# A change to a kernel

A Trainium2 kernel in raw Bass. Each change is traced through the code before it is run; then its result is given, and at the end why.

## The inputs

From the reference program:

~~~python
D_MODEL = 2048
BATCH = 1
SEQ = 256
DEPTH = 1
MEM_LEN = 256
LRU_WIDTH = 2048
LRU_BLOCKS = 16
LRU_BLOCK_DIM = LRU_WIDTH // LRU_BLOCKS
CONV_WIDTH = 4
LRU_C = 8.0
DIFF_HEADS = 8
DIFF_HEAD_DIM = 128
DIFF_V_DIM = 2 * DIFF_HEAD_DIM
DIFF_QK_WIDTH = DIFF_HEADS * 2 * DIFF_HEAD_DIM
DIFF_WIDTH = DIFF_HEADS * DIFF_V_DIM
ROT_DIM = DIFF_HEAD_DIM // 4
ROPE_THETA = 500000.0
Q_BLOCK = 128
MEM_HEADS = 4
MEM_HEAD_DIM = 384
MEM_WIDTH = MEM_HEADS * MEM_HEAD_DIM
N_BRANCHES = 3
PEER_HEADS = 8
N_KEYS = 128
N_EXPERTS = N_KEYS * N_KEYS
PEER_TOPK = 16
PEER_KEY_DIM = 256
PEER_SUBKEY_DIM = PEER_KEY_DIM // 2
PEER_TOKEN_BLOCK = 128
DEEPNORM_ALPHA = (2 * DEPTH) ** 0.25
DEEPNORM_BETA = (8 * DEPTH) ** -0.25
LN_EPS = 1e-5
IN_SPLITS = (LRU_WIDTH, LRU_WIDTH, DIFF_QK_WIDTH, DIFF_QK_WIDTH, DIFF_WIDTH, MEM_WIDTH, N_BRANCHES * D_MODEL)
IN_WIDTH = sum(IN_SPLITS)
kernel_name = "hybrid_rglru_diffattn_memxattn_peer"
~~~

The reference program's inputs, by name, type and shape:

~~~text
x: float32 [1, 256, 2048]
mem: float32 [1, 256, 2048]
positions: int32 [1, 256]
w_in: float32 [1, 2048, 17920]
b_gate: float32 [1, 6144]
conv_w: float32 [1, 4, 2048]
conv_b: float32 [1, 2048]
lru_w_a: float32 [1, 2, 16, 128, 128]
lru_b_a: float32 [1, 2, 2048]
lru_w_i: float32 [1, 2, 16, 128, 128]
lru_b_i: float32 [1, 2, 2048]
lru_lambda: float32 [1, 2, 2048]
diff_lambda: float32 [1, 4, 128]
diff_subln: float32 [1, 256]
w_mem_kv: float32 [1, 2048, 3072]
w_branch_lru: float32 [1, 2048, 2048]
w_branch_diff: float32 [1, 2048, 2048]
w_branch_mem: float32 [1, 1536, 2048]
w_out: float32 [1, 2048, 2048]
ln1_g: float32 [1, 2048]
ln1_b: float32 [1, 2048]
peer_w_q: float32 [1, 2048, 2048]
peer_sub_keys: float32 [1, 8, 2, 128, 128]
peer_u: float32 [1, 16384, 2048]
peer_v: float32 [1, 16384, 2048]
ln2_g: float32 [1, 2048]
ln2_b: float32 [1, 2048]
~~~

## The kernel

This version passes the check below. Parts that the changes do not touch are left out, as marked.

~~~python
import math
from contextlib import ExitStack
import concourse.bass as bass
from concourse import mybir
f32, f32r, i32, u32 = mybir.dt.float32, mybir.dt.float32r, mybir.dt.int32, mybir.dt.uint32
ALU = mybir.AluOpType
ACT = mybir.ActivationFunctionType
AX = mybir.AxisListType
ds = bass.ds
P = 128
D = 2048
TOK = 256
NT = TOK // P
KT = D // P
BLK = 128
WIDE = 512
KQ = 4
UNIT = KT * BLK
HALF = UNIT // 2
MEM = 256
MEM_HEADS, MEM_DIM = 4, 384
MEM_W = MEM_HEADS * MEM_DIM
MB = MEM_W // P
# ... lines 24 to 27 left out
QSCALE, MSCALE = HD ** -0.5, MEM_DIM ** -0.5
# ... lines 29 to 31 left out
PH, NK, TOPK = 8, 128, 16
GROUPS, GC = 4, 32
# ... lines 34 to 43 left out
M_MQ = M_LRU + 2 * KT
M_MEM = M_MQ + MB - 2
M_MK = M_MQ + MB + 2
M_MV = M_MK + MB
# ... lines 48 to 50 left out
M_MD = M_MM + 2 * KT
M_OUT = M_MD + 2 * KT
# ... lines 53 to 55 left out
def layer(nc, x, mem, pos, w_in, b_gate, conv_w, conv_b, lru_w_a, lru_b_a, lru_w_i, lru_b_i, lru_lambda,
# ... lines 57 to 59 left out
    with ctx:
        def sb(name, shape, dt=f32, stack=ctx):
            return stack.enter_context(nc.sbuf_tensor(name, shape, dt))
        def sem(name):
            return ctx.enter_context(nc.semaphore(name))
        raw = [sb(f"raw{s}", [P, UNIT]) for s in range(2)]
        hi = [sb(f"hi{s}", [P, UNIT], f32r) for s in range(2)]
        lo = [sb(f"lo{s}", [P, UNIT], f32r) for s in range(2)]
# ... lines 68 to 71 left out
        mom = sb("mom", [P, 4, 2])
        nmom = sb("nmom", [P, 2])
        rowsum = sb("rowsum", [P, NT, 4])
        base = ExitStack()
        A = ExitStack()
# ... lines 77 to 98 left out
        M = ExitStack()
        mv = sb("mv", [P, 2, MEM_W], f32, M)
# ... lines 101 to 110 left out
        xh = sb("xh", [P, KT, TOK], f32r, A)
        xl = sb("xl", [P, KT, TOK], f32r, A)
        Z1 = ExitStack()
        memh = sb("memh", [P, KT, MEM], f32r, Z1)
        meml = sb("meml", [P, KT, MEM], f32r, Z1)
# ... lines 116 to 151 left out
        rstd = sb("rstd", [P, 4], f32, A)
        A.close()
        B = ExitStack()
        hbuf = sb("hbuf", [P, GC, TOK], f32, B)
        gbuf = sb("gbuf", [P, GC, TOK], f32, B)
        acc = sb("acc", [P, NT, D], f32, B)
        res = sb("res", [P, NT, D], f32, B)
# ... lines 159 to 179 left out
        skT = sb("skT", [P, 2 * PH, NK], f32, B1)
# ... lines 181 to 194 left out
        ps = [ctx.enter_context(nc.psum_tensor(f"ps{b}", [P, 512], f32)) for b in range(8)]
        psU, psT, psS = ps[0:2], ps[2:6], ps[6:8]
        raw_in = [sem("raw_in0"), sem("raw_in1")]
        hi_made = sem("hi_made")
        lo_made = sem("lo_made")
        units_done = sem("units_done")
        turned = sem("turned")
        bank_read = [sem("bank_read0"), sem("bank_read1")]
        tok_read = sem("tok_read")
        consts = sem("consts")
        small_in = sem("small_in")
        vec_turned, vec_ready, set_dve, set_act = sem("vec_turned"), sem("vec_ready"), sem("set_dve"), sem("set_act")
        lru_in, lru_mm, gates_read, xc_kept, in_made = (sem(n) for n in ("lru_in", "lru_mm", "gates_read", "xc_kept", "in_made"))
        exponents, gelu_kept = sem("exponents"), sem("gelu_kept")
        dec_squared, scanned, summed = sem("dec_squared"), sem("scanned"), sem("summed")
        xc_made, decays, w_made, root_made = sem("xc_made"), sem("decays"), sem("w_made"), sem("root_made")
        br_made, br_hi, br_lo = sem("br_made"), sem("br_hi"), sem("br_lo")
        kv_made = sem("kv_made")
        staged = sem("staged")
        mscore, mmax, mexp, mprob, mturned, mpT, mpv, mhi, mlo = (sem("mem_" + n) for n in (
            "score", "max", "exp", "prob", "turned", "probT", "pv", "hi", "lo"))
        gate_made, merge_made, mg_hi, mg_lo = sem("gate_made"), sem("merge_made"), sem("mg_hi"), sem("mg_lo")
        qk_made, rotated, score, smax, sexp, attn, aturned, atT, pv, sqsum, onorm, oturned, ohi, olo, srt = (
# ... lines 218 to 224 stand in the diff
        best_made, best_exp, pick_made, pick_turned, pickT_made, split_gate = (
            sem(n) for n in ("best_made", "best_exp", "pick_made", "pick_turned", "pickT_made", "split_gate"))
        hit_made, hit_keys = sem("hit_made"), sem("hit_keys")
        i2_staged, one2_made, one1_made, gate_mm, gate_read = (
            sem(n) for n in ("i2_staged", "one2_made", "one1_made", "gate_mm", "gate_read"))
        h_made, w_ready, w_hi, w_lo, acc_read = sem("h_made"), sem("w_ready"), sem("w_hi"), sem("w_lo"), sem("acc_read")
        sum_made, res_scaled, res_added = sem("sum_made"), sem("res_scaled"), sem("res_added")
        out_done = sem("out_done")
        passed = sem("passed")
        dve_link, act_link = sem("dve_link"), sem("act_link")
        def settle(eng):
            eng.sem_inc(passed, 1)
        class Link:
            def __init__(self, eng, s):
                self.eng, self.sem, self.n, self.off = eng, s, 0, 0
            def __call__(self, ins):
                ins.then_inc(self.sem, 1)
                self.n += 1
                self.eng.wait_ge(self.sem, self.off + self.n)
            def mark(self, ins):
                ins.then_inc(self.sem, 1)
                self.n += 1
            def wait(self, n):
                self.eng.wait_ge(self.sem, self.off + n)
            def loop(self, count, per, first=0):
                return _Loop(self, count, per, first)
        class _Loop:
            def __init__(self, link, count, per, first):
                self.link, self.count, self.per, self.first = link, count, per, first
# ... lines 254 to 277 left out
        def _(sp_):
# ... lines 279 to 326 left out
            for g in range(GROUPS):
                for n, tab in enumerate((u_v, v_v)):
                    m0 = M_EXP + (2 * g + n) * GC
                    with sp_.Fori(0, GC // 2) as i:
                        for s in range(2):
                            load(m0 + 2 * i + s, s, raw[s][:, :],
                                 tab[:, ds(g * GC + 2 * i + s, 1), :].rearrange("p a d -> p (a d)"))
            sp_.wait_ge(w_ready, GROUPS * GC)
            for n, v in enumerate((ln2_g, ln2_b)):
# ... lines 336 to 344 stand in the diff
                for s_ in sems:
                    pool.sem_inc(s_, n)
            pool.memset(ident[:, :], 0.0).then_inc(consts, 1)
# ... lines 348 to 373 left out
            def lru_finish(q):
                pool.wait_ge(scanned, q + 1)
                pool.tensor_tensor(hst[:, :, 0, :], hst[:, :, 0, :], hst[:, :, 1, :], ALU.add).then_inc(summed, 1)
# ... lines 377 to 380 left out
                pool.tensor_tensor(brl[:, ds(2 * q, 2), :], hst[:, :, 0, :], brh[:, ds(2 * q, 2), :].bitcast(f32),
                                   ALU.subtract).then_inc(summed, 1)
# ... lines 383 to 410 left out
            with pool.Fori(0, MEM_HEADS) as h:
                pool.wait_ge(kv_made, MB + MEM_W // WIDE + MB)
                pool.wait_ge(mpv, h + FREE)
                pool.tensor_copy(mqs[:, :, :], mq[:, ds(h * MC, MC), :]).then_inc(staged, 1)
                pool.tensor_copy(mvs[:, :, :], mv[:, :, ds(h * MEM_DIM, MEM_DIM)]).then_inc(staged, 1)
# ... lines 416 to 426 stand in the diff
            pool.iota(iota16[:, :], [[1, TOPK]], base=0, channel_multiplier=0,
                      allow_small_or_imprecise_dtypes=True).then_inc(consts, 1)
            pool.wait_ge(consts, n + 4)
            with pool.Fori(0, PH) as h:
# ... lines 431 to 442 left out
            with pool.Fori(0, (GROUPS - 1) * STEPS // 2) as n:
                for b in range(2):
                    one_hot2(2 * n + STEPS // 2 + b, b, 2 * n + STEPS + b)
            pool.tensor_scalar(res[:, :, :], res[:, :, :], ALPHA, None, ALU.mult).then_inc(res_scaled, 1)
            pool.wait_ge(acc_read, 8 * (GROUPS - 1))
            pool.wait_ge(res_scaled, 1)
            pool.tensor_tensor(acc[:, :, :], acc[:, :, :], res[:, :, :], ALU.add).then_inc(res_added, 1)
# ... lines 450 to 462 stand in the diff
                        act.wait_ge(units_done, 2 * m - 3 + b // 2)
                    act.wait_ge(turned, j * 4 + (b + 1))
                    act.activation(hi[s][:, b * 512:(b + 1) * 512], psT[b][:, :], ACT.Copy).then_inc(hi_made, 1)
            def result(m, b):
                act.wait_ge(units_done, 2 * m + 2)
            def take_rows(r, m, dst, t):
                for b in range(4):
                    act.wait_ge(turned, 4 * r + b + 1)
                    act.activation(dst[:, 4 * b:4 * b + 4, t * P:(t + 1) * P],
                                   psT[b][:, :].rearrange("p (k c) -> p k c", c=P), ACT.Copy).then_inc(hi_made, 1)
# ... lines 473 to 475 left out
            def setup_vectors():
                act.wait_ge(vec_turned, 1)
                act.activation(vec[:, :, :].rearrange("p a b -> p (a b)")[:, 0:P + 98], psS[0][:, 0:P + 98], ACT.Copy).then_inc(set_act, 1)
                act.activation(ifc[:, :], psS[1][0:ROT, 0:1], ACT.Copy).then_inc(set_act, 1)
            def setup_exp():
                act.wait_ge(set_dve, 1)
                act.activation(spt[:, 1, :], spt[:, 0, :], ACT.Exp, scale=-1.0).then_inc(set_act, 1)
# ... lines 483 to 500 left out
            def lru_decays(q):
                act.wait_ge(gates_read, q + 1 + FREE)
                for d in range(2):
                    for b in range(2):
                        last = act.activation(dec[:, b, d, :], t_r[:, b, d, :], ACT.Exp, bias=nsp[:, ds(2 * q + b + 16 * d, 1)],
                                              scale=nsp[:, ds(2 * q + b + 16 * d, 1)])
                last.then_inc(decays, 1)
                for d in range(2):
                    for b in range(2):
                        last = act.activation(t_r[:, b, d, :], t_r[:, b, d, :], ACT.Tanh, bias=sp[:, ds(2 * q + b + 16 * d, 1)],
                                              scale=sp[:, ds(2 * q + b + 16 * d, 1)])
# ... lines 512 to 543 left out
            def take_block(m, dst, n, s, b):
                result(m, s)
                act.activation(dst[:, ds(n, 1), :].rearrange("p a t -> p (a t)"), psU[b][:, 0:TOK],
                               ACT.Copy).then_inc(bank_read[b], 1)
# ... lines 548 to 561 left out
            with act.Fori(2, MB // 2 - 2) as i:
                m = M_MQ + 2 * i
                for s in range(2):
                    split(m + 1 + s, 1 - s)
                    take_block(m + s, mq, 2 * i + s, s, s)
# ... lines 567 to 578 stand in the diff
                m = M_MK + 2 * i
                for s in range(2):
                    split(m + 1 + s, 1 - s)
                    take_block(m + s, mk, 2 * i + s, s, s)
            with act.Fori(0, MEM_W // WIDE) as g:
                for j in range(4):
                    split(M_MV + 4 * g + j + 1, (j + 1) % 2)
            def gate(m, col):
                result(m, 0)
                act.activation(gt[:, :], psU[0][:, 0:TOK], ACT.Sigmoid, bias=vec[:, 0, ds(col + 80, 1)]).then_inc(bank_read[0], 1)
            with act.Fori(0, MEM_HEADS) as h:
                for k in range(4):
# ... lines 591 to 595 left out
                    if k == 0:
                        act.wait_ge(mmax, h + 1)
                        for t in range(NT):
                            last = act.activation(pm[:, t, :], psS[t][:, 0:MEM], ACT.Exp, bias=nmx[:, t:t + 1],
                                                  scale=MSCALE, accum_out=zs[:, t:t + 1])
                        last.then_inc(mexp, 1)
                    if k == 2:
                        act.wait_ge(mturned, h + 1)
                        act.activation(pmT[:, :, :].rearrange("p a t -> p (a t)"), psT[2][:, :], ACT.Copy).then_inc(mpT, 1)
                    if k == 3:
                        act.wait_ge(mpv, h + 1 + FREE)
                        for c in range(MC):
                            act.activation(brmh[:, ds(h * MC + c, 1), :].rearrange("p a t -> p (a t)"),
                                           psT[(0, 1, 3)[c]][:, 0:TOK], ACT.Copy).then_inc(mhi, 1)
            def softmax_exp(p, hh):
                act.wait_ge(smax, 2 * p + hh + 1)
                for t in range(NT):
                    for j in range(2):
                        c = 4 * hh + 2 * t + j
                        last = act.activation(ex[:, hh, t, j, :], (psS, psT[2:4])[hh][t][:, j * TOK:(j + 1) * TOK], ACT.Exp,
                                              bias=nmx[:, c:c + 1], scale=QSCALE, accum_out=zs[:, c:c + 1])
                last.then_inc(sexp, 1)
            def take_turned_attn(p, hh):
                act.wait_ge(aturned, 2 * p + hh + 1)
                act.activation(at[:, hh, :, :].rearrange("p a t -> p (a t)"), psS[hh][:, :], ACT.Copy).then_inc(atT, 1)
            def head_norm(p):
# ... lines 622 to 628 left out
                act.activation(rstd[:, :], ssq[:, :], ACT.Sqrt).then_inc(sqsum, 1)
            def take_heads(p):
                for hh in range(2):
                    act.wait_ge(oturned, 2 * p + hh + 1)
                    for c in range(2):
                        act.activation(brh[:, ds(4 * p + 2 * hh + c, 1), :].rearrange("p a t -> p (a t)"),
                                       psS[hh][:, c * TOK:(c + 1) * TOK], ACT.Copy, scale=vec[:, 1, 98 + c:99 + c]).then_inc(ohi, 1)
            def attention(p, before=None):
                m = M_D + 12 * p
                for j in range(8):
# ... lines 639 to 641 left out
                    if j == 1 and before is not None:
                        head_norm(before)
                    if j == 4 and before is not None:
                        take_heads(before)
                    if j == 7:
                        softmax_exp(p, 0)
                    result(m + j, j % 2)
# ... lines 649 to 657 stand in the diff
            with act.Fori(1, HEADS // 2) as p:
                attention(p, before=p - 1)
            def merge(i, base_m, col, n0):
                m = base_m + 2 * i
                split(m + 1, 1, MB if n0 == 1 else KT)
# ... lines 663 to 665 left out
                if n0 == 2:
                    act.wait_ge(merge_made, n0 * KT + i + 1 + FREE)
                    act.activation(mh[:, ds(i, 1), :].rearrange("p a t -> p (a t)"),
                                   merged[:, ds(i, 1), :].rearrange("p a t -> p (a t)"), ACT.Copy).then_inc(mg_hi, 1)
# ... lines 670 to 673 left out
            with act.Fori(2, KT) as i:
                merge(i, M_MM, 32, 1)
            with act.Fori(0, KT) as i:
                merge(i, M_MD, 16, 2)
# ... lines 678 to 695 stand in the diff
                    act.activation(x1h[:, 4 * b:4 * b + 4, t * P:(t + 1) * P],
                                   psT[b][:, :].rearrange("p (k c) -> p k c", c=P), ACT.Copy).then_inc(x1_hi, 1)
            def query(h, m, j):
                act.wait_ge(key_score, 2 * h + j - 1 + FREE2)
                result(m + j, j)
                act.activation(qT[:, j, :], psU[j][:, 0:TOK], ACT.Copy).then_inc(bank_read[j], 1)
            with act.Fori(0, PH - 1) as h:
# ... lines 703 to 715 left out
            def split_w(m, s, n):
                act.wait_ge(w_ready, n + 1)
                act.wait_ge(units_done, 2 * m - 2)
                act.activation(wh[s][:, :], wt[:, :], ACT.Copy).then_inc(w_hi, 1)
# ... lines 720 to 724 left out
            for g in range(GROUPS):
# ... lines 726 to 741 left out
                else:
# ... lines 743 to 745 left out
                    act.activation(pickT[:, 0:2, :].rearrange("p a t -> p (a t)"), psS[1][:, :], ACT.Copy).then_inc(pickT_made, 1)
                    act.activation(pickT[:, 2, :], psS[0][:, 0:TOK], ACT.Copy).then_inc(pickT_made, 1)
                    act.wait_ge(pickT_made, 2)
                    act.activation(gate2[:, 0, :], pickT[:, 2, :], ACT.Copy).then_inc(split_gate, 1)
# ... lines 750 to 753 left out
                def vpair(i, last=False):
# ... lines 755 to 760 left out
                    elif g + 1 < GROUPS:
                        split_turned(m + 2, 0, ju + GC)
                with act.Fori(0, GC // 2 - 1) as i:
                    vpair(i)
                vpair(GC // 2 - 1, last=True)
            norm_act(1, gbuf[:, 16:24, :].rearrange("p a b -> p (a b)"))
# ... lines 767 to 777 stand in the diff
                    h = slice(b * 512, (b + 1) * 512)
                    dve.tensor_tensor(lo[s][:, h], psT[b][:, :], hi[s][:, h].bitcast(f32), ALU.subtract).then_inc(lo_made, 1)
            def split_rows(m, hi_, lo_, t):
                for b in range(4):
                    dve.wait_ge(hi_made, (m + PRE) * 4 + b + 1)
                    w = (slice(None), slice(4 * b, 4 * b + 4), slice(t * P, (t + 1) * P))
                    dve.tensor_tensor(lo_[w], psT[b][:, :].rearrange("p (k c) -> p k c", c=P), hi_[w].bitcast(f32),
                                      ALU.subtract).then_inc(lo_made, 1)
            for t in range(NT):
                split_rows(t - PRE, xh, xl, t)
            split(0, 0)
            def setup_sums():
# ... lines 790 to 794 left out
                dve.tensor_reduce(lsum[:, :], lp[:, 0:4:2, :], AX.X, ALU.add).then_inc(set_dve, 1)
# ... lines 796 to 901 left out
            def wide(m, split_, n, take):
                for j in range(4):
                    split_(m + j + 1, (j + 1) % 2)
                dve.wait_ge(units_done, 2 * m + 8)
                take()
            with dve.Fori(2, MB // 2 - 2) as i:
                for s in range(2):
                    split(M_MQ + 2 * i + s + 1, 1 - s)
# ... lines 910 to 925 stand in the diff
            dve.wait_ge(bank_read[0], KT + MB + FREE)
            dve.tensor_copy(mx[:, 0:1], nsp[:, 0:1]).then_inc(kv_made, MB + MEM_W // WIDE + MB)
            with link.loop(MEM_HEADS, 1) as h:
                for k in range(4):
                    m = M_MA + 8 * h + 2 * k
                    split(m + 1, 1)
                    if k == 0:
                        dve.wait_ge(mscore, h + 1)
                        for t in range(NT):
                            last = dve.tensor_reduce(mx[:, t:t + 1], psS[t][:, 0:MEM], AX.X, ALU.max)
# ... lines 936 to 945 left out
                    dve.wait_ge(units_done, 2 * m + 4)
                    dve.wait_ge(bank_read[0], KT + MB + 4 * h + k + 1 + FREE)
                    dve.tensor_tensor(merged[:, ds(4 * h + k, 1), :].rearrange("p a t -> p (a t)"), psU[1][:, 0:TOK],
                                      gt[:, :], ALU.mult).then_inc(merge_made, 1)
                    if k == 3:
                        for c in range(MC):
                            dve.wait_ge(mhi, MC * h + c + 1)
                            w = (slice(None), ds(h * MC + c, 1), slice(None))
                            dve.tensor_tensor(brml[w].rearrange("p a t -> p (a t)"), psT[(0, 1, 3)[c]][:, 0:TOK],
                                              brmh[w].rearrange("p a t -> p (a t)").bitcast(f32), ALU.subtract).then_inc(mlo, 1)
            def rotary(p, hh):
                dve.wait_ge(bank_read[1], KT + MB + 4 * p + 2 * hh + 2 + FREE)
                dve.wait_ge(bank_read[0], KT + MB + KT + 4 * p + 2 * hh + 2 + FREE)
# ... lines 959 to 988 left out
            def head_norm(p):
                dve.wait_ge(sqsum, 2 * p + 1)
                dve.tensor_scalar(ssq[:, :], ssq[:, :], 1.0 / VD, EPS, ALU.mult, ALU.add).then_inc(srt, 1)
                dve.wait_ge(sqsum, 2 * p + 2)
                dve.reciprocal(rstd[:, :], rstd[:, :]).then_inc(srt, 1)
# ... lines 994 to 999 left out
            def take_heads(p):
                for hh in range(2):
                    dve.wait_ge(ohi, 4 * p + 2 * hh + 2)
                    for c in range(2):
                        w = (slice(None), ds(4 * p + 2 * hh + c, 1), slice(None))
                        dve.scalar_tensor_tensor(brl[w].rearrange("p a t -> p (a t)"), psS[hh][:, c * TOK:(c + 1) * TOK],
                                                 vec[:, 1, 98 + c:99 + c], brh[w].rearrange("p a t -> p (a t)").bitcast(f32),
                                                 ALU.mult, ALU.subtract).then_inc(olo, 1)
            def attention(p, before=None):
                m = M_D + 12 * p
                for j in range(7):
                    split(m + j + 1, (j + 1) % 2)
                    if j == 1 and before is not None:
                        head_norm(before)
                    if j == 4:
                        rotary(p, 0)
                        if before is not None:
                            take_heads(before)
                softmax_max(p, 0)
                split(m + 8, 0)
                attn_weights(p, 0)
# ... lines 1021 to 1029 stand in the diff
                    last = dve.tensor_copy(vv[:, t, :], psT[t][:, :])
                last.then_inc(tok_read, 1)
            attention(0)
            with link.loop(HEADS // 2 - 1, 14, first=1) as p:
                attention(p, before=p - 1)
            def merge(i, base_m, n0, between=lambda: None):
                m = base_m + 2 * i
                split(m + 1, 1, MB if n0 == 1 else KT)
                split(m + 2, 0)
                between()
                dve.wait_ge(units_done, 2 * m + 4)
                dve.wait_ge(bank_read[0], n0 * KT + MB + KT + 4 * 4 + i + 1 + FREE)
                link(dve.tensor_tensor(pt[:, :], psU[1][:, 0:TOK], gt[:, :], ALU.mult))
                mg = merged[:, ds(i, 1), :].rearrange("p a t -> p (a t)")
                dve.tensor_tensor(mg, mg, pt[:, :], ALU.add).then_inc(merge_made, 1)
                if n0 == 2:
                    dve.wait_ge(mg_hi, i + 1)
                    w = (slice(None), ds(i, 1), slice(None))
                    dve.tensor_tensor(ml[w].rearrange("p a t -> p (a t)"), mg,
                                      mh[w].rearrange("p a t -> p (a t)").bitcast(f32), ALU.subtract).then_inc(mg_lo, 1)
            merge(0, M_MM, 1, lambda: head_norm(HEADS // 2 - 1))
            merge(1, M_MM, 1)
            take_heads(HEADS // 2 - 1)
            with link.loop(KT - 2, 1, first=2) as i:
                merge(i, M_MM, 1)
            with link.loop(KT, 1) as i:
                merge(i, M_MD, 2)
            dve.wait_ge(res_in, 16 * NT)
            with dve.Fori(0, D // WIDE // 2) as g2:
                for k in range(2):
                    g = 2 * g2 + k
                    def take():
                        for t in range(2):
                            r = res[:, t, ds(g * WIDE, WIDE)]
                            last = dve.scalar_tensor_tensor(r, r, ALPHA, psT[2 * k + t][:, :], ALU.mult, ALU.add,
# ... lines 1065 to 1099 stand in the diff
                    w = (slice(None), slice(4 * b, 4 * b + 4), slice(t * P, (t + 1) * P))
                    dve.tensor_tensor(x1l[w], psT[b][:, :].rearrange("p (k c) -> p k c", c=P), x1h[w].bitcast(f32),
                                      ALU.subtract).then_inc(x1_lo, 1)
            def top16(*rows):
# ... lines 1104 to 1147 left out
            dve.wait_ge(top_done, 2 * PH + FREE2)
# ... lines 1149 to 1158 left out
            def picks(h):
# ... lines 1160 to 1165 left out
                                  iota16[:, :].unsqueeze(1).unsqueeze(1).broadcast_to([P, 2 * NT, TOPK, TOPK]),
                                  ALU.is_equal).then_inc(hit_made, 1)
                dve.wait_ge(best_exp, h + 1 + FREE)
                link(dve.reciprocal(rzb[:, :], zb[:, :]))
# ... lines 1170 to 1175 stand in the diff
                tok = ds(k * GT, GT)
                dve.wait_ge(gate_mm, step - 1 + FREE2)
                if own:
                    link(dve.tensor_copy(i2s[b][:, :], pickT[:, 1, tok]))
# ... lines 1180 to 1190 left out
            def take_gates(step, b, k):
                dve.wait_ge(gate_mm, step + 1 + FREE2)
                dve.tensor_reduce(gbuf[:, :, ds(k * GT, GT)],
                                  psS[b][:, 0:GT * 2 * GC].rearrange("p (k h c) -> p c k h", h=2, c=GC),
                                  AX.X, ALU.add).then_inc(gate_read, 1)
            def weigh(m, s, c, n):
                dve.wait_ge(w_lo, n + FREE)
                cc = (slice(None), ds(c, 1), slice(None))
                dve.tensor_tensor(wt[:, :], hbuf[cc].rearrange("p a t -> p (a t)"), gbuf[cc].rearrange("p a t -> p (a t)"),
                                  ALU.mult).then_inc(w_ready, 1)
            def split_w(s, n):
                dve.wait_ge(w_hi, n + 1)
                dve.tensor_tensor(wl[s][:, :], wt[:, :], wh[s][:, :].bitcast(f32), ALU.subtract).then_inc(w_lo, 1)
# ... lines 1204 to 1214 stand in the diff
                    dve.wait_ge(split_gate, 2)
                    def round0(i, last=False):
                        for s in range(2):
# ... lines 1218 to 1262 left out
                for t in range(NT):
                    if t == 0:
                        dve.wait_ge(sum_made, g + 1)
                    else:
                        dve.wait_ge(units_done, 2 * (mv_ + GC))
                    for n in range(4):
                        w = (slice(None), t, slice(n * 512, (n + 1) * 512))
                        bank = ps[4 * t + n][:, :]
                        if g == 0:
                            dve.tensor_copy(acc[w], bank).then_inc(acc_read, 1)
                        elif g + 1 < GROUPS:
                            dve.tensor_tensor(acc[w], acc[w], bank, ALU.add).then_inc(acc_read, 1)
# ... lines 1275 to 1286 stand in the diff
                return pe.transpose(psT[bank][:, q * P:(q + 1) * P], src, identity[:, :])
            def unit(m, s, b, ah, al, kt, reads, taken=None, mid=lambda: None, mid_at=KT // 2, mem_before=False):
                pe.wait_ge(lo_made, (m + PRE) * 4 + 2)
                pe.wait_ge(taken or bank_read[b % 2], reads + FREE)
                w_h, w_l = k3(hi[s]), k3(lo[s])
                for k in range(kt):
                    if k == mid_at:
                        mid()
                    if k == KT // 2:
                        pe.wait_ge(lo_made, (m + PRE) * 4 + 4)
                    o = ps[b][:, 0:TOK]
                    one = pe.matmul(o, w_h[:, k, :], ah[:, k, :], start=k == 0, stop=False)
                    if mem_before and k == 0:
                        one.then_inc(units_done, 2)
                    pe.matmul(o, w_h[:, k, :], al[:, k, :], start=False, stop=False)
                    last = pe.matmul(o, w_l[:, k, :], ah[:, k, :], start=False, stop=k == kt - 1)
                    if k in (KT // 2 - 1, kt - 1):
                        last.then_inc(units_done, 1)
            def wide(m, ah, al, reads, after=lambda j: None, b=0):
                for j in range(4):
                    s = j % 2
                    w_h, w_l = w3(hi[s]), w3(lo[s])
                    for half in range(2):
                        pe.wait_ge(lo_made, (m + j + PRE) * 4 + 2 * (half + 1))
                        if j == 0 and half == 0:
                            pe.wait_ge(tok_read, reads + FREE)
                        for t in range(2):
                            for k in (2 * half, 2 * half + 1):
                                a_h = ah[:, KQ * j + k, t * P:(t + 1) * P]
                                a_l = al[:, KQ * j + k, t * P:(t + 1) * P]
                                o = psT[b + t][:, :]
                                pe.matmul(o, a_h, w_h[:, k, :], start=j == 0 and k == 0, stop=False)
                                pe.matmul(o, a_h, w_l[:, k, :], start=False, stop=False)
                                last = pe.matmul(o, a_l, w_h[:, k, :], start=False, stop=j == 3 and k == KQ - 1)
                        last.then_inc(units_done, 1)
                    after(j)
# ... lines 1323 to 1336 left out
            turn_rows(1 - PRE, 1, lambda b: pe.wait_ge(lo_made, b + 1))
            pe.wait_ge(lo_made, 8)
# ... lines 1339 to 1346 left out
            def lru_round(r, first=False):
                for b in range(2):
# ... lines 1349 to 1352 left out
                    unit(m, 0, 6 * b, xh, xl, KT, read)
                    if first and b == 0:
                        turn_vectors()
                    unit(m + 1, 1, 6 * b + 1, xh, xl, KT, read, mid=lambda: lru_products(r, b), mid_at=3 * KT // 4)
            lru_round(0, first=True)
            with pe.Fori(1, KT // 2) as r:
                lru_round(r)
            with pe.Fori(0, MB // 2 - 2) as i:
                for s in range(2):
                    unit(M_MQ + 2 * i + s, s, s, xh, xl, KT, KT + i)
            unit(M_MEM - 2, 0, 0, xh, xl, KT, KT + MB // 2 - 2)
# ... lines 1364 to 1377 stand in the diff
            pe.wait_ge(bank_read[1], rd + FREE)
            with pe.Fori(0, MEM_HEADS) as h:
                for k in range(4):
                    m = M_MA + 8 * h + 2 * k
                    unit(m, 0, 0, xh, xl, KT, rd + 4 * h + k)
# ... lines 1383 to 1409 left out
            def scores(p, hh):
                pe.wait_ge(rotated, 2 * p + hh + 1)
                if hh == 0:
                    pe.wait_ge(olo, 4 * p + FREE)
                for t in range(NT):
                    for j in range(2):
                        last = pe.matmul((psS, psT[2:4])[hh][t][:, j * TOK:(j + 1) * TOK], qk[:, 4 * hh + j, t * P:(t + 1) * P],
                                         qk[:, 4 * hh + 2 + j, :], start=True, stop=True)
                last.then_inc(score, 1)
            def turn_attn(p, hh):
                pe.wait_ge(attn, 2 * p + hh + 1)
                for b in range(2):
                    for t in range(NT):
                        last = pe.transpose(psS[hh][:, (2 * b + t) * P:(2 * b + t + 1) * P], ex[:, hh, t, 0, b * P:(b + 1) * P], ident[:, :])
                last.then_inc(aturned, 1)
            def values(p):
                pe.wait_ge(tok_read, MEM_W // WIDE + p + 1 + FREE)
# ... lines 1427 to 1440 left out
            def attention(p, before=None):
                m = M_D + 12 * p
                for j in range(8):
                    unit(m + j, j % 2, j % 2, xh, xl, KT, rd - merges * (j % 2) + 4 * p + j // 2,
                         mid=(lambda: scores(p, 0)) if j == 6 else lambda: None)
                    if j == 0 and before is not None:
                        values(before)
# ... lines 1448 to 1454 stand in the diff
            rd += 4 * (HEADS // 2)
            pe.wait_ge(bank_read[1], rd - merges + FREE)
            def merge_mem(i, between=lambda: None):
                unit(M_MM + 2 * i, 0, 0, xh, xl, KT, rd + i)
                between()
                unit(M_MM + 2 * i + 1, 1, 1, brmh, brml, MB, KT + i, merge_made)
# ... lines 1461 to 1478 left out
            pe.wait_ge(sub_in, 16)
            pe.wait_ge(tok_read, MEM_W // WIDE + HEADS // 2 + D // WIDE + FREE)
            keys_raw = gbuf[:, 0:8, :].rearrange("p a b -> p (a b)")
            for b in range(4):
                for q in range(4):
                    last = turn(keys_raw[:, (4 * b + q) * P:(4 * b + q + 1) * P], b, q)
                last.then_inc(sub_turned, 1)
            for t in range(NT):
                for b in range(4):
                    pe.wait_ge(ln_done, 2 * t + b // 2 + 1)
# ... lines 1489 to 1523 left out
            for g in range(GROUPS):
# ... lines 1525 to 1552 left out
                if g == 0:
# ... lines 1554 to 1556 left out
                    for k in range(3):
                        dst = psS[1] if k < 2 else psS[0]
# ... lines 1559 to 1624 left out
~~~

## The check

Each version is built for the chip and then run in the instruction-level simulator with its race detector on. The run must end, and the outputs must be finite and agree with the reference within bounds. A version can fail by a data race, a semaphore race, a deadlock, NaN or inf, wrong values, a read of memory that it has not written, or a refusal by the build. The simulator fills memory that was never written with NaN and refuses most reads of bytes that still belong to an earlier tile.

## Change 1, to the kernel above

~~~diff
--- before.py
+++ after.py
@@ -218,7 +218,7 @@
             sem("d_" + n) for n in ("qk", "rotated", "score", "max", "exp", "attn", "turned", "attnT", "pv",
                                     "sqsum", "onorm", "oturned", "hi", "lo", "root"))
         res_in, sub_in, ln1_in, ln2_in = sem("res_in"), sem("sub_in"), sem("ln1_in"), sem("ln2_in")
-        ln_dve, ln_act, ln_done = sem("ln_dve"), sem("ln_act"), sem("ln_done")
+        ln_mean, ln_dve, ln_act, ln_done = sem("ln_mean"), sem("ln_dve"), sem("ln_act"), sem("ln_done")
         x1_hi, x1_lo, sub_turned, sk_made = sem("x1_hi"), sem("x1_lo"), sem("sub_turned"), sem("sk_made")
         x1_turned = sem("x1_turned")
         q_made, key_score, top_done = sem("q_made"), sem("key_score"), sem("top_done")
@@ -336,9 +336,11 @@
                 sp_.dma_start(gbuf[:, 8 * n:8 * n + 8, :].rearrange("p a b -> p (a b)"),
                               v[0].partition_broadcast(P)).then_inc(ln2_in, 16)
             for t in range(NT):
-                sp_.wait_ge(ln_done, 2 * NT + 2 * t + 2)
-                sp_.dma_start(out[0, t * P:(t + 1) * P, :], res[:, t, :]).then_inc(out_done, 16)
-            sp_.wait_ge(out_done, 16 * NT)
+                for half in range(2):
+                    sp_.wait_ge(ln_done, 2 * NT + 2 * t + half + 1)
+                    h = slice(half * D // 2, (half + 1) * D // 2)
+                    sp_.dma_start(out[0, t * P:(t + 1) * P, h], res[:, t, h]).then_inc(out_done, 16)
+            sp_.wait_ge(out_done, 16 * 2 * NT)
         @block.gpsimd
         def _(pool):
             for n, sems in start_free:
@@ -416,11 +418,13 @@
             pool.wait_ge(units_done, 2 * M_OUT)
             for t in range(NT):
                 pool.dma_start(res[:, t, :], x[0, t * P:(t + 1) * P, :]).then_inc(res_in, 16)
-            for v, dst in ((ln1_g, 0), (ln1_b, 8)):
+                pool.wait_ge(units_done, 2 * (M_OUT + 2 * t + 2))
+            pool.dma_start(gbuf[:, 0:8, :].rearrange("p a b -> p (a b)").rearrange("p (a b) -> p a b", b=P),
+                           sub_keys[0].rearrange("h j n c -> n (h j) c")).then_inc(sub_in, 16)
+            for n_, (v, dst) in enumerate(((ln1_g, 0), (ln1_b, 8))):
+                pool.wait_ge(units_done, 2 * (M_OUT + 2 * n_ + 6))
                 pool.dma_start(hbuf[:, dst:dst + 8, :].rearrange("p a b -> p (a b)"),
                                v[0].partition_broadcast(P)).then_inc(ln1_in, 16)
-            pool.dma_start(gbuf[:, 0:8, :].rearrange("p a b -> p (a b)").rearrange("p (a b) -> p a b", b=P),
-                           sub_keys[0].rearrange("h j n c -> n (h j) c")).then_inc(sub_in, 16)
             pool.wait_ge(ln_done, 2 * NT)
             pool.iota(iota[:, :], [[1, P]], base=0, channel_multiplier=0,
                       allow_small_or_imprecise_dtypes=True).then_inc(consts, 1)
@@ -450,13 +454,15 @@
         @block.scalar
         def _(act):
             link = Link(act, act_link)
-            def split(m, s, kt=KT, free=True):
+            def split(m, s, kt=KT, free=True, into=None, after=None):
+                d = s if into is None else into
+                u = m - 2 if after is None else after
                 act.wait_ge(raw_in[s], (m + PRE - s) * 8 + 16)
                 for q in range(2):
                     if free:
-                        act.wait_ge(units_done, 2 * m - 3 + q)
+                        act.wait_ge(units_done, 2 * u + 1 + q)
                     h = slice(q * HALF, min((q + 1) * HALF, kt * BLK))
-                    act.activation(hi[s][:, h], raw[s][:, h], ACT.Copy).then_inc(hi_made, 2)
+                    act.activation(hi[d][:, h], raw[s][:, h], ACT.Copy).then_inc(hi_made, 2)
             def split_turned(m, s, j):
                 for b in range(4):
                     if b % 2 == 0:
@@ -567,12 +573,12 @@
             split(M_MEM - 1, 1)
             take_block(M_MEM - 2, mq, MB - 4, 0, 0)
             take_rows(2, M_MEM, memh, 0)
+            split(M_MEM + 1, 1, into=0, after=M_MEM - 2)
             take_block(M_MEM - 1, mq, MB - 3, 1, 1)
-            split(M_MEM + 1, 1)
             take_rows(3, M_MEM + 2, memh, 1)
+            split(M_MEM + 3, 1, after=M_MEM - 1)
             take_block(M_MEM + 1, mq, MB - 2, 1, 0)
-            split(M_MEM + 3, 1)
-            split(M_MK, 0)
+            split(M_MK, 0, after=M_MEM + 1)
             take_block(M_MEM + 3, mq, MB - 1, 1, 1)
             act.wait_ge(summed, KT)
             with act.Fori(0, MB // 2) as i:
@@ -649,9 +655,9 @@
                     act.activation(qk[:, j, :], psU[j % 2][:, 0:TOK], ACT.Copy).then_inc(bank_read[j % 2], 1)
                 split(m + 9, 1)
                 split(m + 10, 0)
+                take_turned_attn(p, 0)
+                split(m + 11, 1)
                 softmax_exp(p, 1)
-                split(m + 11, 1)
-                take_turned_attn(p, 0)
                 split(m + 12, 0)
                 take_turned_attn(p, 1)
             attention(0)
@@ -678,18 +684,21 @@
             with act.Fori(0, D // WIDE) as g:
                 for j in range(4):
                     split(M_OUT + 4 * g + j + 1, (j + 1) % 2)
-            def norm_act(k, scratch):
-                act.wait_ge(ln_dve, 3 * k + 1)
+            def norm_act(k, scratch, between=lambda: None):
                 for t in range(NT):
+                    act.wait_ge(ln_mean, NT * k + t + 1)
                     act.activation(scratch, res[:, t, :], ACT.Square, bias=nmom[:, t:t + 1],
                                    accum_out=mom[:, 1, t:t + 1]).then_inc(ln_act, 1)
-                    act.wait_ge(ln_dve, 3 * k + t + 2)
+                    if t == 0:
+                        between()
+                    act.wait_ge(ln_dve, NT * k + t + 1)
                     act.activation(mom[:, 2, t:t + 1], mom[:, 1, t:t + 1], ACT.Sqrt).then_inc(ln_act, 1)
             act.activation(mom[:, 3, :], ident[:, 0:2], ACT.Sqrt)
-            norm_act(0, hbuf[:, 16:24, :].rearrange("p a b -> p (a b)"))
-            for b in range(4):
-                act.wait_ge(sub_turned, b + 1)
-                act.activation(skT[:, 4 * b:4 * b + 4, :].rearrange("p a n -> p (a n)"), psT[b][:, :], ACT.Copy).then_inc(sk_made, 1)
+            def take_sub_keys():
+                for b in range(4):
+                    act.wait_ge(sub_turned, b + 1)
+                    act.activation(skT[:, 4 * b:4 * b + 4, :].rearrange("p a n -> p (a n)"), psT[b][:, :], ACT.Copy).then_inc(sk_made, 1)
+            norm_act(0, hbuf[:, 16:24, :].rearrange("p a b -> p (a b)"), take_sub_keys)
             for t in range(NT):
                 for b in range(4):
                     act.wait_ge(x1_turned, 4 * t + b + 1)
@@ -767,11 +776,12 @@
         @block.vector
         def _(dve):
             link = Link(dve, dve_link)
-            def split(m, s, kt=KT):
+            def split(m, s, kt=KT, into=None):
+                d = s if into is None else into
                 for q in range(2):
                     dve.wait_ge(hi_made, (m + PRE) * 4 + 2 * (q + 1))
                     h = slice(q * HALF, min((q + 1) * HALF, kt * BLK))
-                    dve.tensor_tensor(lo[s][:, h], raw[s][:, h], hi[s][:, h].bitcast(f32), ALU.subtract).then_inc(lo_made, 2)
+                    dve.tensor_tensor(lo[d][:, h], raw[s][:, h], hi[d][:, h].bitcast(f32), ALU.subtract).then_inc(lo_made, 2)
             def split_turned(m, s):
                 for b in range(4):
                     dve.wait_ge(hi_made, (m + PRE) * 4 + (b + 1))
@@ -910,16 +920,16 @@
             split(M_MEM - 1, 1)
             for t in range(NT):
                 split_rows(M_MEM + 2 * t, memh, meml, t)
-                split(M_MEM + 2 * t + 1, 1)
+                split(M_MEM + 2 * t + 1, 1, into=t)
             split(M_MK, 0)
             with dve.Fori(0, MB // 2) as i:
                 for s in range(2):
                     split(M_MK + 2 * i + s + 1, 1 - s)
             dve.wait_ge(summed, KT)
-            with dve.Fori(0, MEM_W // WIDE) as g:
+            for g in range(MEM_W // WIDE):
                 def take():
                     for t in range(2):
-                        last = dve.tensor_copy(mv[:, t, ds(g * WIDE, WIDE)], psT[t][:, :])
+                        last = dve.tensor_copy(mv[:, t, g * WIDE:(g + 1) * WIDE], psT[g % 2 * 2 + t][:, :])
                     last.then_inc(tok_read, 1)
                 wide(M_MV + 4 * g, split, g, take)
             dve.wait_ge(bank_read[1], KT + MB + FREE)
@@ -1021,9 +1031,9 @@
                 split(m + 9, 1)
                 rotary(p, 1)
                 split(m + 10, 0)
+                split(m + 11, 1)
                 softmax_max(p, 1)
                 attn_weights(p, 1)
-                split(m + 11, 1)
                 split(m + 12, 0)
                 dve.wait_ge(units_done, 2 * m + 24)
                 for t in range(2):
@@ -1065,35 +1075,42 @@
                                                             accum_out=rowsum[:, t, ds(g, 1)])
                         last.then_inc(tok_read, 1)
                     wide(M_OUT + 4 * g, split, g, take)
-            def norm(k, gain, bias):
-                dve.wait_ge((ln1_in, ln2_in)[k], 32)
-                link(dve.tensor_reduce(mom[:, 0, :], rowsum[:, :, :], AX.X, ALU.add))
-                dve.tensor_scalar(nmom[:, :], mom[:, 0, :], -1.0 / D, None, ALU.mult).then_inc(ln_dve, 1)
-                dve.wait_ge(ln_dve, 3 * k + 1)
-                def centre(t):
-                    dve.scalar_tensor_tensor(acc[:, t, :], res[:, t, :], nmom[:, t:t + 1], gain, ALU.add, ALU.mult)
-                def variance(t):
-                    dve.wait_ge(ln_act, 4 * k + 2 * t + 1)
+            class Norm:
+                def __init__(self, k, gain, bias):
+                    self.k, self.gain, self.bias = k, gain, bias
+                    dve.wait_ge((ln1_in, ln2_in)[k], 32)
+                def mean(self, t):
+                    link(dve.tensor_reduce(mom[:, 0, t:t + 1], rowsum[:, t, :], AX.X, ALU.add))
+                    dve.tensor_scalar(nmom[:, t:t + 1], mom[:, 0, t:t + 1], -1.0 / D, None, ALU.mult).then_inc(ln_mean, 1)
+                    dve.wait_ge(ln_mean, NT * self.k + t + 1)
+                def centre(self, t):
+                    dve.scalar_tensor_tensor(acc[:, t, :], res[:, t, :], nmom[:, t:t + 1], self.gain, ALU.add, ALU.mult)
+                def variance(self, t):
+                    dve.wait_ge(ln_act, 4 * self.k + 2 * t + 1)
                     dve.tensor_scalar(mom[:, 1, t:t + 1], mom[:, 1, t:t + 1], 1.0 / D, EPS, ALU.mult, ALU.add).then_inc(ln_dve, 1)
-                def rstd_(t):
-                    dve.wait_ge(ln_act, 4 * k + 2 * t + 2)
+                def rstd(self, t):
+                    dve.wait_ge(ln_act, 4 * self.k + 2 * t + 2)
                     link(dve.reciprocal(mom[:, 2, t:t + 1], mom[:, 2, t:t + 1]))
-                def scale(t, half):
+                def scale(self, t, half):
                     h = slice(half * D // 2, (half + 1) * D // 2)
-                    dve.scalar_tensor_tensor(res[:, t, h], acc[:, t, h], mom[:, 2, t:t + 1], bias[:, h],
+                    dve.scalar_tensor_tensor(res[:, t, h], acc[:, t, h], mom[:, 2, t:t + 1], self.bias[:, h],
                                              ALU.mult, ALU.add).then_inc(ln_done, 1)
-                centre(0)
-                variance(0)
-                centre(1)
-                rstd_(0)
-                scale(0, 0)
-                variance(1)
-                scale(0, 1)
-                rstd_(1)
-                scale(1, 0)
-                scale(1, 1)
+                def last_tile(self):
+                    self.centre(1)
+                    self.rstd(0)
+                    self.scale(0, 0)
+                    self.variance(1)
+                    self.scale(0, 1)
+                    self.rstd(1)
+                    self.scale(1, 0)
+                    self.scale(1, 1)
             dve.wait_ge(tok_read, MEM_W // WIDE + HEADS // 2 + D // WIDE + FREE)
-            norm(0, hbuf[:, 0:8, :].rearrange("p a b -> p (a b)"), hbuf[:, 8:16, :].rearrange("p a b -> p (a b)"))
+            norm = Norm(0, hbuf[:, 0:8, :].rearrange("p a b -> p (a b)"), hbuf[:, 8:16, :].rearrange("p a b -> p (a b)"))
+            norm.mean(0)
+            norm.mean(1)
+            norm.centre(0)
+            norm.variance(0)
+            norm.last_tile()
             for t in range(NT):
                 for b in range(4):
                     dve.wait_ge(x1_hi, 4 * t + b + 1)
@@ -1170,6 +1187,7 @@
                 for t in range(NT):
                     last = dve.tensor_scalar(pick[:, 2, t, ds(h * TOPK, TOPK)], eb[:, t, :], rzb[:, t:t + 1], None, ALU.mult)
                 link(last)
+            def pick_keys(h):
                 dve.wait_ge(hit_keys, h + 1)
                 link(dve.tensor_reduce(pick[:, 0:2, :, ds(h * TOPK, TOPK)].rearrange("p j t r -> p (j t) r"), hit, AX.X, ALU.add))
             def one_hots(step, b, k, own=False):
@@ -1204,11 +1222,17 @@
             for g in range(GROUPS):
                 mu, mv_ = M_EXP + 2 * g * GC, M_EXP + (2 * g + 1) * GC
                 if g == 0:
-                    with link.loop(PH, 14) as h:
+                    def choose(h, before=None):
                         split_turned(mu + 2 * h + 1, 1)
+                        if before is not None:
+                            pick_keys(before)
                         best_pairs(h)
                         split_turned(mu + 2 * h + 2, 0)
                         picks(h)
+                    choose(0)
+                    with link.loop(PH - 1, 14, first=1) as h:
+                        choose(h, before=h - 1)
+                    pick_keys(PH - 1)
                     dve.tensor_copy(rzb[:, 0:1], zb[:, 0:1]).then_inc(pick_made, 1)
                     dve.wait_ge(split_gate, 1)
                     dve.tensor_tensor(gate2[:, 1, :], pickT[:, 2, :], gate2[:, 0, :].bitcast(f32), ALU.subtract).then_inc(split_gate, 1)
@@ -1275,12 +1299,20 @@
                         else:
                             if t == 0 and n == 0:
                                 dve.wait_ge(res_added, 1)
+                                norm = Norm(1, gbuf[:, 0:8, :].rearrange("p a b -> p (a b)"),
+                                            gbuf[:, 8:16, :].rearrange("p a b -> p (a b)"))
                             dve.scalar_tensor_tensor(res[w], bank, 1.0, acc[w], ALU.mult, ALU.add,
                                                      accum_out=rowsum[:, t, n:n + 1]).then_inc(acc_read, 1)
+                    if g + 1 == GROUPS:
+                        dve.wait_ge(acc_read, 8 * g + 4 * (t + 1))
+                        norm.mean(t)
+                        if t == 0:
+                            norm.centre(0)
+                            norm.variance(0)
                 dve.wait_ge(acc_read, 8 * (g + 1))
                 if g + 1 < GROUPS:
                     split_turned(mv_ + GC, 0)
-            norm(1, gbuf[:, 0:8, :].rearrange("p a b -> p (a b)"), gbuf[:, 8:16, :].rearrange("p a b -> p (a b)"))
+            norm.last_tile()
         @block.tensor
         def _(pe):
             def turn(src, bank, q, identity=ident):
@@ -1364,14 +1396,14 @@
             pe.wait_ge(gates_read, KT // 2 + FREE)
             turn_rows(M_MEM, 0, lambda b: None)
             unit(M_MEM - 1, 1, 1, xh, xl, KT, KT + MB // 2 - 2)
-            unit(M_MEM + 1, 1, 0, xh, xl, KT, KT + MB // 2 - 1, mem_before=True,
+            unit(M_MEM + 1, 0, 0, xh, xl, KT, KT + MB // 2 - 1, mem_before=True,
                  mid=lambda: turn_rows(M_MEM + 2, 0, lambda b: pe.wait_ge(lo_made, (M_MEM + PRE) * 4 + b + 1)))
             unit(M_MEM + 3, 1, 1, xh, xl, KT, KT + MB // 2 - 1, mem_before=True)
             with pe.Fori(0, MB // 2) as i:
                 for s in range(2):
                     unit(M_MK + 2 * i + s, s, s, memh, meml, KT, KT + MB // 2 + i)
-            with pe.Fori(0, MEM_W // WIDE) as g:
-                wide(M_MV + 4 * g, memh, meml, g)
+            for g in range(MEM_W // WIDE):
+                wide(M_MV + 4 * g, memh, meml, max(g - 1, 0), b=g % 2 * 2)
             rd = KT + MB
             pe.wait_ge(kv_made, 1)
             pe.wait_ge(summed, KT)
@@ -1448,7 +1480,7 @@
                     if j == 3 and before is not None:
                         turn_heads(before)
                 wide(m + 8, xh, xl, MEM_W // WIDE + p,
-                     after=lambda j: (lambda: scores(p, 1), lambda: turn_attn(p, 0), lambda: turn_attn(p, 1), lambda: None)[j]())
+                     after=lambda j: (lambda: turn_attn(p, 0), lambda: scores(p, 1), lambda: None, lambda: turn_attn(p, 1))[j]())
             attention(0)
             with pe.Fori(1, HEADS // 2) as p:
                 attention(p, before=p - 1)
~~~

### Trace

1. Hunks in order.
- `ln_mean` semaphore added.
- sync: output DMAs split into halves, `out_done` target 64.
- gpsimd: `units_done` waits placed between the `res`, `sub_keys`, `ln1_g` and `ln1_b` loads, and `sub_keys` moved ahead.
- scalar `split`: gains `into`/`after`. Memory splits: M_MEM+1 goes to slot 0 and M_MEM+3 stays in slot 1. `take_turned_attn(p, 0)` moves before `softmax_exp(p, 1)`. `norm_act` waits on `ln_mean` and takes the sub keys inside.
- vector `split`: gains `into`. `mv` takes alternate psT[0:2] and psT[2:4]. `split(m + 11, 1)` moves earlier. Norm becomes a class. `pick_keys` is deferred by one head.
- tensor: unit M_MEM+1 uses slot 0, `wide` for mv uses `b=g % 2 * 2`, attention `after` order changes.

2. Output DMAs. `scale` runs (0,0), (0,1), (1,0), (1,1), each adding 1 to `ln_done`, which starts this norm at 2*NT = 4. The waits are 5, 6, 7, 8. Each DMA reads the half already finished. Four DMAs add 64 and the wait is `16 * 2 * NT` = 64. These counts agree.

3. gpsimd loads. The queue is now: wait `units_done` >= 2*M_OUT; DMA res t=0; wait >= 2*(M_OUT+2); DMA res t=1; wait >= 2*(M_OUT+4); sub_keys; wait 2*(M_OUT+6); ln1_g; wait 2*(M_OUT+8); ln1_b. Question: can `units_done` reach 2*M_OUT+4 before the second `res` DMA is issued?
The count per unit: `result(m, b)` waits 2*m+2 for unit m, `unit` adds 1 at each half, and `wide` adds 1 per half for each j. The turned units M_MEM and M_MEM+2 get theirs through `one.then_inc(units_done, 2)`. So 2*M_OUT+4 means that units M_OUT and M_OUT+1 are both complete.

4. What unit M_OUT+1 needs. In `wide` on the tensor engine, j=1, half=0 does `pe.wait_ge(lo_made, (m + j + PRE) * 4 + 2 * (half + 1))`, that is (M_OUT+1+PRE)*4+2. The vector queue supplies it. Its last merge has i = KT-1 = 15 and m = M_MD+30 = M_OUT-2, since `M_OUT = M_MD + 2 * KT`. That merge does `split(m + 1, ...)` and `split(m + 2, 0)`, so `lo_made` stands at (M_OUT+PRE)*4+4.
Next on that queue comes `dve.wait_ge(res_in, 16 * NT)`, that is 32. Only after it does `wide(M_OUT + 4 * g, split, g, take)` start with `split_(m + j + 1, ...)` = split M_OUT+1. The wait is outside `take`, before the loop.

5. The increments of `res_in`: the only printed ones are the two DMAs, 16 each. The first brings it to 16. The second stands behind `pool.wait_ge(units_done, 2 * (M_OUT + 2))`. With unit M_OUT done, `units_done` is 2*M_OUT+2, two short. The tensor engine stands at `lo_made` for M_OUT+1, two short; the vector engine stands at `res_in` 32 with 16; gpsimd stands at `units_done`. That is a closed cycle.

6. Could something else break it? The `FREE` offsets appear in waits as `+ FREE`, and no `units_done` or `res_in` wait carries one, so no preset credit covers the gap. The scalar engine can split M_OUT+1 into hi, but `lo_made` comes from the vector engine alone. The tensor lines that call `wide` for M_OUT are left out, yet the vector engine and gpsimd already block each other whatever they contain, because any M_OUT+1 product needs a lo half not yet made. In the code before the change both `res` DMAs were issued right after 2*M_OUT, so the vector wait was met. The cycle is on every schedule.

7. Memory slots. ACT writes hi[0] for M_MEM+1 after 2*(M_MEM-2)+1+q, the last reader of hi[0]; M_MEM+3 writes hi[1] after unit M_MEM-1; M_MK, which is M_MEM+4, writes hi[0] after M_MEM+1. Vector `into=t` gives lo[0] and lo[1], and PE reads slots 0 and 1. Banks: `bank_read[0]` reaches KT+MB/2-1 from M_MEM-2, so unit M_MEM+1 proceeds. These close.

8. mv banks: g=0 writes psT[0:2], g=1 psT[2:4] with target max(0,0)=0, g=2 psT[0:2] with target 1, which is the take of g=0. The old contents of psT[2:4] were read before `lo_made` for M_MEM+3, which PE has already awaited. After the takes, `kv_made` follows them on the vector queue. Sound.

9. Attention order: ACT now takes turn 0, splits m+11, then does exp 1. PE runs `turn_attn(p, 0)` after j=0, `scores(p, 1)` after j=1 and `turn_attn(p, 1)` after j=3. `turn_attn(p, 0)` needs `attn`, made by `attn_weights(p, 0)` before rotary 1. Unit m+11 (j=3) is split before `softmax_max(p, 1)` on the vector engine. No cycle shows there.

10. Norm: mean(0) raises `ln_mean` to 1 and mean(1) to 2; ACT waits NT*k+t+1. `ln_dve` is now 2 per norm, matching NT*k+t+1. For k=1 the statistics of tile 0 wait on `acc_read` 8*g+4. `take_sub_keys` sits between Square and Sqrt of tile 0 and needs only `sub_turned`. Nothing there comes ahead of step 5.

11. Weighing: the cycle of steps 3 to 6 is certain and is met at the start of the output projection. The earlier changed parts traced clean. The forecast is a hang: gpsimd waits for unit M_OUT+1, the tensor engine for its lo half, and the vector engine for the second `res` load.

Verdict before the run: it deadlocks (chance of passing: 3 in 100).

### Result

The version deadlocked.

~~~text
DeadlockException: Deadlock detected!
simulate(): machine quiescent with 29 timeline(s) still parked — deadlock:
  core 0 I-1020: parked on SemWait { wait: SyncWait { sync_type: semaphore, id: 104, ant_name: Some("units_done"), wait_mode: sem_ge_imm, wait_value: Some(432), wait_reg: None }, receive_overhead_ns: 8 }
  core 0 I-10464: parked on SemWait { wait: SyncWait { sync_type: semaphore, id: 103, ant_name: Some("lo_made"), wait_mode: sem_ge_reg, wait_value: None, wait_reg: Some("PE_tmp_10461") }, receive_overhead_ns: 29 }
  core 0 I-13959: parked on SemWait { wait: SyncWait { sync_type: semaphore, id: 101, ant_name: Some("raw_in1"), wait_mode: sem_ge_reg, wait_value: None, wait_reg: Some("Activation_tmp_2515") }, receive_overhead_ns: 4 }
  core 0 I-4978: parked on SemWait { wait: SyncWait { sync_type: semaphore, id: 162, ant_name: Some("res_in"), wait_mode: sem_ge_imm, wait_value: Some(32), wait_reg: None }, receive_overhead_ns: 11 }
  core 0
~~~

## Trying a fix

Steps 4 and 5 found it: `res_in` parked at 32 is the vector wait before the output loop, `units_done` at 432 gpsimd's `2 * (M_OUT + 2)`, `lo_made` the tensor engine's. Moving the vector wait into `take()`, its first reader of `res`, keeps the spaced loads.

~~~diff
--- before.py
+++ after.py
@@ -1065,9 +1065,9 @@
             with link.loop(KT, 1) as i:
                 merge(i, M_MD, 2)
-            dve.wait_ge(res_in, 16 * NT)
             with dve.Fori(0, D // WIDE // 2) as g2:
                 for k in range(2):
                     g = 2 * g2 + k
                     def take():
+                        dve.wait_ge(res_in, 16 * NT)
                         for t in range(2):
                             r = res[:, t, ds(g * WIDE, WIDE)]
~~~

The vector engine can now make the lo halves of M_OUT+1 to M_OUT+4 first. Units up to M_OUT+3 complete, gpsimd passes its wait after two units and issues the second load, and `take` then finds 32. Later gpsimd waits end at M_OUT+8, inside the sixteen units. Repeating the wait is harmless, as the count never falls. The remaining risk is a fault in the norm or deferred pick code, which the hang kept from running. Chance of passing: 86 in 100.

The patched version passed the check.

The pass confirms that the wait's place closed the cycle; the patched version was not run on a chip. It cures the fault: the reader of `res` still waits for both loads and the spaced loads stay, at the price of a repeated wait. Moving gpsimd's first pacing wait behind the second load would also serve, but gives up that spacing. Reading 432 as gpsimd's wait rests on left-out lines. No run tested the other hunks alone.

## Why change 1 failed

The deciding rule comes from the code: each queue meets its waits in order, so a wait placed ahead of a loop also holds back everything that the loop would make for other engines. Before the change gpsimd issued both `res` loads after the single wait for `2 * M_OUT`, so neither of them depended on work behind the vector wait. A chip would hang as well, since the Trainium skill's page on debugging hangs names unsatisfiable semaphore waits as a cause; not run.

The trace in hindsight. The forecast of a deadlock was right, and steps 4 and 5 decided it; both hold. The message shows the parked waits but not the semaphores' current values, so the shortfalls rest on the trace. Step 6 noted that the tensor call of `wide` for M_OUT is left out and argued that the cycle does not depend on it; the parked `lo_made` wait agrees. The patched version keeps the memory slots, the alternating mv banks and the attention order of steps 7 to 9, and the norm of step 10, so its pass settles those doubts for the simulator only.

To carry over. When a load is paced by a progress count, find the wait for that load's completion on each consumer queue, and check that reaching the count does not need, directly or through another queue, work queued behind that wait.
